# A change to a kernel

A Trainium2 kernel in raw Bass. Each change is traced through the code before it is run; then its result is given, and at the end why.

## The inputs

From the reference program:

~~~python
D_MODEL = 1024
BATCH = 1
SEQ = 512
DEPTH = 1
GRID_W = 64
CTX_LEN = 256
MLA_HEADS = 8
QK_NOPE = 64
QK_ROPE = 32
QK_DIM = QK_NOPE + QK_ROPE
V_DIM = 64
Q_LORA = 384
KV_LORA = 256
ROPE_THETA = 10000.0
Q_BLOCK = 128
F_GROUPS = 4
F_GROUP_DIM = 128
D_F = F_GROUPS * F_GROUP_DIM
OFF_Q = 0
OFF_KV = OFF_Q + Q_LORA
OFF_KPE = OFF_KV + KV_LORA
OFF_F = OFF_KPE + QK_ROPE
OFF_GA = OFF_F + D_F
OFF_GB = OFF_GA + D_MODEL
N_IN = OFF_GB + D_MODEL
N_EXPERTS = 16
D_EXPERT = 512
CAPACITY_FACTOR = 2
EPS = 1e-6
LRU_HEADS = 16
LRU_HEAD_DIM = 64
D_LRU = LRU_HEADS * LRU_HEAD_DIM
SC_GROUPS = 8
SC_GROUP_DIM = 64
D_SC = SC_GROUPS * SC_GROUP_DIM
D_MIX = D_LRU + D_SC
D_IN = 2 * D_LRU + 3 * D_SC
LRU_CONV_WIDTH = 4
SC_CONV_WIDTH = 3
RG_C = 8.0
D_FF = 3 * D_MODEL
FFN_CONV_WIDTH = 3
_drawn_inputs = setup_inputs
def setup_inputs(seed=0):
    out = dict(first_inputs(seed))
    for name, value in second_inputs(seed + 1).items():
        if name != "x":
            out[name + "_2"] = value
    return out
def setup_inputs(seed=0):
    import zlib
    import numpy as np
    out = dict(_drawn_inputs(seed))
    spreads = {}
    factors = {'ctx': 5.746,
     'c_ctx': 4.001,
     'b_mod': 3.425,
     'norm1_g': 8.0,
     'q_a_norm_g': 8.0,
     'kv_a_norm_g': 8.0,
     'w_q_up': 3.367,
     'q_norm_g': 8.0,
     'k_norm_g': 8.0,
     'norm2_g': 7.982,
     'norm1_g_2': 3.651,
     'lru_ba_2': 64.0,
     'lru_bx_2': 64.0,
     'norm2_g_2': 22.408,
     'final_g_2': 7.484,
     'lru_conv_b_2': 8.0}
    for name, (base, spread) in spreads.items():
        noise = np.random.default_rng([zlib.crc32(name.encode()), seed]).standard_normal(out[name].shape)
        drawn = base * np.exp(spread * noise) if base else spread * noise
        out[name] = __import__('jax').numpy.asarray(drawn.astype(out[name].dtype))
    for name, factor in factors.items():
        out[name] = (out[name] * factor).astype(out[name].dtype)
    return out
~~~

## The kernel

This version passes the check below. Parts that the changes do not touch are left out, as marked.

~~~python
import concourse.bass as bass
from concourse import mybir
from contextlib import ExitStack
F32 = mybir.dt.float32
F32R = mybir.dt.float32r
I32 = mybir.dt.int32
U32 = mybir.dt.uint32
ALU = mybir.AluOpType
ACT = mybir.ActivationFunctionType
AX = mybir.AxisListType
P = 128
T = 512
TC = 256
TK = T + TC
D = 1024
KD = D // P
EPS = 1e-6
# ... lines 18 to 25 left out
TT = T // P
# ... lines 27 to 30 left out
PAIRS = NE // 2
# ... lines 32 to 34 left out
FF = 3072 // P
QUARTERS = 4
FQ = FF // QUARTERS
# ... lines 38 to 44 left out
B = 128
# ... lines 46 to 48 left out
FH = T // 2
HH = H // 2
QW = HH * QK
# ... lines 52 to 71 left out
        self.at = {}
    def add(self, *name):
        assert name not in self.at, name
        self.at[name] = len(self.at)
# ... lines 76 to 82 left out
        self.bank, self.freed, self.prev = [], [], []
# ... lines 84 to 117 left out
def raw_chunks():
# ... lines 119 to 123 left out
    for name, k, split in SECTIONS:
        if name == "mod_b":
            continue
# ... lines 127 to 133 left out
RAW_OF_RAW = [n for n, (s, _) in enumerate(CHUNKS) if not s]
RAW_OF_SPLIT = [n for n, (s, _) in enumerate(CHUNKS) if s]
SPLIT0 = {s: section_start(s, True) for s, _, sp in SECTIONS if sp}
RAW_N = {s: sum(k for _, k, _ in SECTIONS[:i]) for i, (s, _, _) in enumerate(SECTIONS)}
# ... lines 138 to 148 left out
def split_steps():
# ... lines 150 to 187 left out
    for q in range(QUARTERS):
        for i in range(FQ):
# ... lines 190 to 192 left out
RES2 = 2 * KD + PAIRS * KD
PRE_Q = 2 * KD + QL + KL
PRE_SC = PRE_Q + KD
PRE_FF = PRE_SC + SC + LRU
GATES_AFTER = {3: (0,), 4: (1, 2), 5: (3,), 6: (4,), 7: (5,)}
GATES_LAST = (6, 7)
X_BANKS = (3, 4, 0, 1, 6, 0, 1, 6)
R_BANKS = (2, 2, 3, 2, 2, 2, 2, 3)
# ... lines 201 to 208 stand in the diff
    s1 = SPLIT0["s1"]
    p.add("ssqx_rows", by="act", bank=6)
    p.add("ssq_x", by=("rcol_done", 1), bank=5)
    for g in range(4):
        p.add("rows", g, by="act", bank=6)
# ... lines 214 to 217 left out
    p.add("ssq_cc", by=("rcol_done", 2), bank=7)
# ... lines 219 to 228 left out
    p.add("ssq_c", by=("rcol_done", 3))
# ... lines 230 to 245 left out
    for half in range(2):
# ... lines 247 to 257 left out
    def four_o(j, bank=None):
        p.add("four_o", j, by=("resid_done", j + 1), split=blocks(s1, S1_FO[j], NF), bank=bank)
# ... lines 260 to 304 left out
    for t, half in X_TOK[2:4]:
        p.add("x_tok", t, half, by="act")
    p.add("aff_t", bank=7)
    for t, half in X_TOK[4:]:
# ... lines 309 to 334 left out
        for half in range(2):
# ... lines 336 to 360 left out
    for j in range(KD):
        p.add("mix_o", j, by=("resid_done", RES2 + j + 1), split=blocks(SPLIT0["w_out_2"], j * 12 * B, 12),
# ... lines 363 to 365 left out
    for q in range(QUARTERS):
        for i in range(FQ):
            p.add("ff_g", q, i, by=("accg_done", q * FQ + i + 1), split=blocks(w, (q * 144 + i * 16) * B, 8))
            p.add("ff_u", q, i, by=("accu_done", q * FQ + i + 1), split=blocks(w, (q * 144 + i * 16 + 8) * B, 8))
        for j in range(KD):
            p.add("ff_o", q, j, by=("resid_done", RES2 + (1 + q) * KD + j + 1), split=blocks(w, (q * 144 + 96 + j * 6) * B, 6))
    return p
PLAN = make_plan()
TILE = PLAN.tiles
# ... lines 375 to 389 left out
FFN_TILES = 2 * FQ + KD
FFN_CHUNKS = 9
def build(nc, stream, cols_d, x_d, ctx_d, router_d, wab_d, rope_d, rope_t_d, rot_d, dftc_d, ident_d, iota_d, xt_d, out):
    with ExitStack() as ctx:
        base = 16512
        def at(name, kb, shape, dt=F32):
            return nc.alloc_sbuf_tensor_at(name, shape, dt, offset=base + int(kb * 1024))
        def sem(name):
            return ctx.enter_context(nc.semaphore(name))
# ... lines 399 to 402 left out
        R = 80
        x1 = at("x1", R + 96, [P, KD, T])
# ... lines 405 to 407 left out
        ident = at("ident", R + 125.25, [P, P])
# ... lines 409 to 412 left out
        def part(off, n):
            return small[:, off:off + n]
        a1, a1c, a2 = part(0, 8), part(8, 8), part(16, 8)
        eps, csil = part(24, 1), part(32, 16)
        nc8, c8 = part(64, 8), part(72, 8)
        sp_z, sp_s, sp_s2, sp_p = part(80, 8), part(88, 8), part(96, 8), part(104, 8)
# ... lines 419 to 424 stand in the diff
        hc_lo = at("hc_lo", R + 40, [P, KD, TC], F32R)
        x0 = at("x0", R + 48, [P, KD, T])
        c0 = at("c0", R + 64, [P, KD, TC])
        sq_x0 = at("sq_x0", R + 72, [P, KD, T])
        sq_c0 = at("sq_c0", R + 88, [P, KD, TC])
        pre = at("pre", R + 96, [P, 2, T])
        mod_in = [at(f"mod_in{i}", R + kb, [P, KD, 2 * P]) for i, kb in enumerate((0, 16, 8, 24, 32, 40, 72, 80))]
# ... lines 432 to 461 left out
        four_sin = at("four_sin", R + 76, [P, 2, FH])
# ... lines 463 to 468 left out
        k_tok = [at(f"k_tok{t}", R + kb, [P, H, QK]) for t, kb in enumerate((104, 107, 110, 28, 12, 15))]
# ... lines 470 to 477 left out
        probs = [at(f"probs{k}", R + kb, [P, T]) for k, kb in enumerate((92, 94, 96, 32, 42, 44))]
# ... lines 479 to 492 left out
        sq_acc3 = at("sq_acc3", R + 88, [P, T])
        router_g = at("router_g", R + 88, [P, KD, 32])
        lg_sb = at("lg_sb", R + 90, [P, T])
        xg = at("xg", R + 32, [P, 4, D])
        tokid = at("tokid", R + 126.5 + 184 / 256, [P, TT, 2], F32R)
        ids = at("ids", R + 126.5 + 192 / 256, [P, PAIRS], U32)
        h2t = at("h2t", R + 56, [P, TT, D])
# ... lines 500 to 502 left out
        ye_hi = at("ye_hi", R + 72, [P, 2, D], F32R)
        ye_lo = at("ye_lo", R + 80, [P, 2, D], F32R)
# ... lines 505 to 537 left out
        ylru_lo = at("ylru_lo", R + 64, [P, LRU, T], F32R)
        ff_hi = at("ff_hi", R + 48, [P, FQ, T], F32R)
        ff_lo = at("ff_lo", R + 60, [P, FQ, T], F32R)
        acc_g = at("acc_g", R + 0, [P, 2, T])
        acc_u = at("acc_u", R + 4, [P, 2, T])
        ff_gl = at("ff_gl", R + 8, [P, 2, T])
# ... lines 544 to 550 stand in the diff
        psum = nc.alloc_psum_tensor("psum", [P, 8, T], F32)
        first_pre = psum[:, PLAN.bank[TILE["rows", 0]], :]
        raw_full = [sem(f"raw_full{i}") for i in range(NRAW)]
        ex_full = [sem(f"ex_full{i}") for i in range(NEX)]
        ex_used = sem("ex_used")
# ... lines 556 to 562 left out
        tile_full = sem("tile_full")
# ... lines 564 to 580 left out
        sq_done = sem("sq_done")
        sq_added = sem("sq_added")
        group_summed = sem("group_summed")
        rows_copied = sem("rows_copied")
        cols_done = sem("cols_done")
        pre_done = sem("pre_done")
        act_seq = sem("act_seq")
        dve_seq = sem("dve_seq")
# ... lines 589 to 600 left out
        resid_done = sem("resid_done")
        router_g_done = sem("router_g_done")
        rcol_done = sem("rcol_done")
# ... lines 604 to 625 left out
        v_ready = sem("v_ready")
        mult_done = sem("mult_done")
        glu_done = sem("glu_done")
        acc_done = sem("acc_done")
        accg_done = sem("accg_done")
# ... lines 631 to 636 stand in the diff
        out_done = sem("out_done")
        z_done = sem("z_done")
        gl_in = sem("gl_in")
        lru_i_done = sem("lru_i_done")
        gl_done = sem("gl_done")
        ffz_done = sem("ffz_done")
        freeing = {"act": freed_act, "dve": freed_dve, "lo_done": lo_done, "resid_done": resid_done,
# ... lines 644 to 646 left out
                   "rcol_done": rcol_done, "lru_b_done": lru_b_done}
        block = ctx.enter_context(nc.Block())
        def col(name, j=0, n=1):
            return cols[:, COLS[name] + j:COLS[name] + j + n]
        def bank(*name):
            return psum[:, PLAN.bank[TILE[name]], :]
        def full(eng, *name):
            eng.wait_ge(tile_full, TILE[name] + 1)
        @block.sync
        def _(sp):
            sp.dma_start(cols[:], cols_d).then_inc(cols_in, 16)
            def load(n, slot):
                sp.dma_start(raw[:, slot, :], stream[n, :, :]).then_inc(raw_full[slot], 16)
            for i in range(4):
                sp.dma_start(x0[:, 2 * i:2 * i + 2, :], x_d[:, 2 * i:2 * i + 2, :]).then_inc(x_in[i], 16)
            sp.dma_start(ident[:], ident_d).then_inc(ident_in, 16)
            def load_mod(i):
                sp.dma_start(mod_in[i][:], stream[len(CHUNKS) + PAIRS * EX_CHUNKS + i, :, :]
# ... lines 665 to 672 left out
            sp.wait_ge(tile_full, TILE["ssqx_rows"] + 1)
            load_mod(6)
            load_mod(7)
            sp.dma_start(c0[:], ctx_d).then_inc(ctx_in, 16)
            load(3, 3)
            sp.dma_start(dftc[:], dftc_d).then_inc(consts_in, 16)
            sp.dma_start(iota[:], iota_d).then_inc(consts_in, 16)
            sp.dma_start(router[:], router_d).then_inc(consts_in, 16)
            sp.dma_start(rotm[:], rot_d).then_inc(consts_in, 16)
            sp.dma_start(rope_cs[NOPE:QK, :, :], rope_d).then_inc(consts_in, 16)
            sp.dma_start(rope_t[:], rope_t_d).then_inc(consts_in, 16)
            def refill(n):
                split, k = CHUNKS[n - NRAW]
                if split:
                    sp.wait_ge(w_lo_done, k + 1)
                else:
                    sp.wait_ge(macc_done, k + 1)
# ... lines 690 to 692 left out
            def load_ex(m):
                sp.dma_start(ex(m), stream[len(CHUNKS) + m, :, :]).then_inc(ex_full[m % NEX], 16)
            for i, m in enumerate(EX_FIRST[:-1]):
                if i < NRAW:
                    sp.wait_ge(w_lo_done, CHUNKS[RING_EX - NRAW + i][1] + 1)
                elif i < NRAW + 2 * NHL:
                    sp.wait_ge(tile_full, LAST["split", LAST_SPLIT - NHL + (i - NRAW) // 2] + 1)
                else:
                    sp.wait_ge(tile_full, TILE["merged", KD - 1] + 1)
                load_ex(m)
            for t, half in X_TOK:
                w = slice(half * T, half * T + T)
                sp.wait_ge(freed_act, PLAN.freed_count(TILE["x_tok", t, half]))
                sp.dma_start(xt_d[t * P:(t + 1) * P, w], h2t[:, t, w]).then_inc(xt_in, 16)
            sp.wait_ge(xt_in, 16 * len(X_TOK))
            sp.wait_ge(gathered[0], 16)
            load_ex(EX_FIRST[-1])
            def load_next(n):
                sp.wait_ge(ex_used, last_in(n % NRAW) + 1)
                load(n, n % NRAW)
            for m in range(NEX, PAIRS * EX_CHUNKS):
                if m == PAIRS * EX_CHUNKS - 2:
                    load_next(RING_EX)
                sp.wait_ge(ex_used, m - NEX + 1)
                load_ex(m)
            for n in range(RING_EX + 1, RING_EX + NRAW):
# ... lines 719 to 732 stand in the diff
            nc.gpsimd.memset(ones[:], 1.0).then_inc(ones_done, 1)
            for s in range(2):
                if s == 0:
                    pool.wait_ge(w_hi_first, 1)
                else:
                    pool.wait_ge(w_hi_done, 1)
                w = slice(s * CH // 2, (s + 1) * CH // 2)
                nc.gpsimd.tensor_tensor(w_lo[:, 0, w], raw[:, 0, w], w_hi[:, 0, w].bitcast(F32), ALU.subtract)\
                    .then_inc(w_lo_first if s == 0 else w_lo_done, 1)
            def lo(c, slot, raw_slot):
# ... lines 743 to 745 left out
                if c == LAST_SPLIT + 1:
                    pool.wait_ge(lo_done, SPLITS["g", KD - 1] + 1)
                    w = slice(0, CH // 2)
                    nc.gpsimd.tensor_tensor(w_lo[:, slot, w], raw[:, raw_slot, w], w_hi[:, slot, w].bitcast(F32),
                                            ALU.subtract).then_inc(w_lo_half, 1)
                    w = slice(CH // 2, CH)
# ... lines 752 to 756 left out
            def gather_tokens():
                pool.wait_ge(xt_in, 16 * len(X_TOK))
                for i in range(PAIRS):
                    pool.wait_ge(ids_done, i + 1)
                    if i >= 4:
                        pool.wait_ge(tile_full, TILE["xe", i - 4, 1] + 1)
# ... lines 763 to 765 left out
            def add_probs(h):
                if h >= 2:
                    pool.wait_ge(tile_full, TILE["sums", h // 2 - 1] + 1)
                acc = psums[h % 2]
                for k in range(1, KT if h < H - 1 else KT - 1):
# ... lines 771 to 773 left out
                    nc.gpsimd.tensor_tensor(acc[:], probs[0][:] if k == 1 else acc[:], probs[k][:], ALU.add)\
# ... lines 775 to 783 left out
        def _(pe):
            mm = nc.tensor.matmul
            seen = [0]
            def open_tile(*name):
                t = TILE[name]
                prev = PLAN.prev[t]
                if prev is not None:
                    pe.wait_ge(freeing[PLAN.freed[prev][0]], PLAN.freed_count(prev))
                return psum[:, PLAN.bank[t], :]
            def weights(base, off, width):
# ... lines 794 to 802 left out
                elif c + 1 > seen[0]:
# ... lines 804 to 806 left out
            def mm3(o, w, x, start, stop):
                mm(o, w[0], x[0], start=start, stop=False)
                mm(o, w[0], x[1], start=False, stop=False)
                return mm(o, w[1], x[0], start=False, stop=stop)
            def done(ins):
                ins.then_inc(tile_full, 1)
# ... lines 813 to 842 left out
            def columns(o, at, src, tiles, rows=P, start=True, stop=True):
                for t in range(tiles):
                    last = mm(o[:, at + t:at + t + 1], src[:, t * P:(t + 1) * P], one[0:rows, :],
                              start=start and t == 0, stop=stop, skip_group_check=True)
                return last
# ... lines 848 to 853 left out
            def wait_rcol():
                rcols[0] += 1
                pe.wait_ge(rcol_done, rcols[0])
# ... lines 857 to 866 left out
            for j in range(KD):
                pe.wait_ge(sq_done, j // 2 + 1)
# ... lines 869 to 898 left out
            for k in range(KD):
                for i in range(QL + KL):
# ... lines 901 to 907 left out
                    if k == 5 and i == 2:
                        o = open_tile("ssqc_rows")
                        pe.wait_ge(sq_done, 5)
# ... lines 911 to 954 left out
            for g in range(NF + 1):
                if g < NF:
                    pe.wait_ge(lo_done, SPLITS["f", g] + 1)
                    for half in range(2):
                        o = open_tile("f_ch", g, half)
                        for t in range(2):
                            tok = slice((2 * half + t) * P, (2 * half + t + 1) * P)
# ... lines 962 to 981 left out
            for half in range(2):
                for t in range(TT):
                    o = open_tile("uq", half, t)
                    tok = slice(t * P, t * P + P)
# ... lines 986 to 1008 left out
            def token_rows(o, t, off):
                tok = slice(t * P, t * P + P)
# ... lines 1011 to 1077 left out
            for h in range(H):
                b = h % 2
                for k in range(KT):
# ... lines 1081 to 1084 left out
                    tok = slice(k * P, k * P + P)
# ... lines 1086 to 1105 left out
            added = [0]
            def acc_columns(acc):
                added[0] += KD - 2
                pe.wait_ge(sq_added, added[0])
                columns(psum[:, 7, :], 0, acc[:], TT, stop=False)
            def last_columns(norm, buf, slots):
                pe.wait_ge(sq_done, SQ0 + (norm + 1) * KD)
                columns(psum[:, 7, :], 0, buf[:, (KD - 2) % slots, :], TT, start=False).then_inc(cols_done, 1)
            def group_squares(b):
                for i in range(4):
                    pe.wait_ge(sq_done, SQ0 + KD + 4 * b + i + 1)
                    last = mm(psum[32 * i:32 * i + 32, 6, :], ones[:, 0:32], sq_8[:, 4 * b + i, :], start=b == 0, stop=b == 1)
                last.then_inc(group_summed, 1)
            def group_columns():
# ... lines 1120 to 1122 left out
                last.then_inc(cols_done, 1)
            def rstd_rows():
                wait_rcol()
                broadcast(psum[:, 6, :], 0, TT).then_inc(bc_full, 1)
# ... lines 1127 to 1131 left out
            def logit_rows(b):
                pe.wait_ge(resid_done, KD + 4 * b + 4)
# ... lines 1134 to 1234 left out
            for i in range(PAIRS):
# ... lines 1236 to 1263 left out
                for k in range(FE):
                    last = nc.tensor.transpose(o[:, k * P:(k + 1) * P], act_r[:, k * P:(k + 1) * P], ident[:])
# ... lines 1266 to 1280 left out
            def gates(j):
                o_r, o_i = open_tile("lru_r", j), open_tile("lru_i", j)
                pe.wait_ge(conv_done, j + 1)
                for s in range(2):
                    a, b = slice(s * HD, s * HD + HD), slice((1 - s) * HD, (1 - s) * HD + HD)
                    last_r = mm(o_r[a, :], wab[a, 0, j, :], conv_u[a, j % 3, :], start=True, stop=True)
                    if s == 1:
                        done(last_r)
                    last_i = mm(o_i[b, :], wab[a, 1, j, :], conv_u[a, j % 3, :], start=True, stop=True)
# ... lines 1290 to 1301 left out
            project_two((open_tile("lru_x", 0), open_tile("lru_x", 1)),
                        lambda i, k: weights(w2, (i * KD + k) * B, B), bx, SPLITS["g", 0], behind=sums_behind)
# ... lines 1304 to 1306 left out
            project_two((open_tile("lru_x", 2),), lambda i, k: weights(w2, (2 * KD + k) * B, B), bx, SPLITS["g", 0],
                        behind=rows_behind)
# ... lines 1309 to 1316 left out
            for j in range(SC):
                for i, name in enumerate(("sc_c", "sc_x", "sc_b")):
# ... lines 1319 to 1332 left out
            def bank_free(q, t):
                t -= 5
                if t < 0 and isinstance(q, int) and q == 0:
                    prev = PLAN.prev[FFN0 + t + 5]
                    pe.wait_ge(freeing[PLAN.freed[prev][0]], PLAN.freed_count(prev))
                elif t < 0:
                    pe.wait_ge(resid_done, q * KD + RES2 + t + KD + 1)
                elif t < 2 * FQ:
# ... lines 1341 to 1347 stand in the diff
                    if c + 1 > got[0]:
                        pe.wait_ge(w_lo_done, q * FFN_CHUNKS + ffc + c + 1)
                        got[0] = c + 1
                    return w_hi[:, (ffc + c) % NHL, o:o + B], w_lo[:, (ffc + c) % NHL, o:o + B]
                bank_free(q, 0)
                bank_free(q, 1)
                project_two((psum[:, 0, :], psum[:, 1, :]), lambda i, k: ww((i * KD + k) * B), bx, SPLITS["g2", 0])
                behind(1)
                for t in range(2, FFN_TILES):
                    if t == 2 * FQ:
                        bank_free(q, t)
                        bank_free(q, t + 1)
                        for k in range(FQ):
                            pe.wait_ge(lo_done, q * FQ + SPLITS["ff", 0, k] + 1)
                            for i in range(2):
                                last = mm3(psum[:, (t + i) % 5, :], ww((2 * FQ * KD + i * FQ + k) * B),
                                           (ff_hi[:, k, :], ff_lo[:, k, :]), k == 0, k == FQ - 1)
                                if k == FQ - 1:
                                    done(last)
# ... lines 1367 to 1372 stand in the diff
                        for k in range(KD):
                            last = mm3(o, ww((t * KD + k) * B), bx(k), k == 0, k == KD - 1)
                    else:
                        j = t - 2 * FQ
                        for k in range(FQ):
                            last = mm3(o, ww((2 * FQ * KD + j * FQ + k) * B), (ff_hi[:, k, :], ff_lo[:, k, :]),
                                       k == 0, k == FQ - 1)
                    done(last)
                    behind(t)
            def norm_behind(t):
                if t == 1:
                    acc_columns(sq_acc2)
                    last_columns(2, sq_2, 4)
                if t == 2:
                    rstd_rows()
# ... lines 1388 to 1415 stand in the diff
            A = nc.scalar.activation
            nsplit = [0]
            def split_weights(t):
                while 0 < nsplit[0] < NSPLIT and SPLIT_DUE[nsplit[0]] <= t:
                    c = nsplit[0]
                    n = RAW_OF_SPLIT[c]
                    if SPLIT_DUE[c]:
                        act.wait_ge(tile_full, SPLIT_DUE[c])
# ... lines 1424 to 1426 left out
                    A(w_hi[:, c % NHL, :], raw[:, n % NRAW, :], ACT.Copy).then_inc(w_hi_done, 1)
# ... lines 1428 to 1432 left out
            def hi(dst, src, **kw):
                A(dst, src, ACT.Identity if "bias" in kw else ACT.Copy, **kw).then_inc(hi_done, 1)
            pres = [0]
            def hi_of_pre(dst, src, **kw):
                pres[0] += 1
                act.wait_ge(pre_done, pres[0])
                hi(dst, src, **kw)
            act.wait_ge(cols_in, 16)
            A(csil, col("cond", 0, 16), ACT.Silu)
            act.wait_ge(cpad_zero, 1)
            A(cpad[:, :, 0:2], col("cond", 0, 16).rearrange("p (k c) -> p k c", c=2), ACT.Silu).then_inc(silu_done, 1)
            for i in range(4):
                act.wait_ge(x_in[i], 16)
                A(sq_x0[:, 2 * i:2 * i + 2, :], x0[:, 2 * i:2 * i + 2, :], ACT.Square).then_inc(sq_done, 1)
            def rows_copy(g):
# ... lines 1448 to 1450 left out
                A(mod_rows[:, g % 2, :], o, ACT.Copy).then_inc(freed_act, 1)
            def h_hi_part(j):
                hi_of_pre(h_hi[:, j, :], first_pre if j == 0 else pre[:, j % 2, :], bias=mod[:, j, 0:1])
            A(sum_x[:], take("ssqx_rows"), ACT.Copy).then_inc(freed_act, 1)
            for g in range(4):
                if g == 3:
                    act.wait_ge(ctx_in, 16)
                    A(sq_c0[:], c0[:], ACT.Square).then_inc(sq_done, 1)
                rows_copy(g)
                if g == 0:
                    act.wait_ge(raw_full[0], 16)
                    A(w_hi[:, 0, 0:CH // 2], raw[:, 0, 0:CH // 2], ACT.Copy).then_inc(w_hi_first, 1)
                for j in range(2 * g, 2 * g + 2):
                    h_hi_part(j)
                    if j == 0:
                        A(w_hi[:, 0, CH // 2:CH], raw[:, 0, CH // 2:CH], ACT.Copy).then_inc(w_hi_done, 1)
                        nsplit[0] += 1
            A(sum_c[:], take("ssqc_rows")[:, 0:TC], ACT.Copy).then_inc(freed_act, 1)
            for j in range(KD):
                hi_of_pre(hc_hi[:, j, :], pre[:, j % 2, 0:TC], bias=mod[:, j, 1:2])
            act.wait_ge(consts_in, 16 * 6)
            A(dftc_hi[:], dftc[:], ACT.Copy).then_inc(act_seq, 1)
            def square(dst, src):
                A(dst, src, ACT.Square).then_inc(sq_done, 1)
# ... lines 1475 to 1479 left out
            for s in range(2):
                w = slice(T, TK) if s else slice(0, T)
                A(sqk[NOPE:QK, w], take("kpe", s)[0:ROPE, 0:w.stop - w.start], ACT.Square).then_inc(act_seq, 1)
# ... lines 1483 to 1490 left out
            for g in range(NF + 1):
# ... lines 1492 to 1499 left out
                if g >= 1:
                    A(four_sin[:, g % 2, :], take("four_s", g - 1)[:, 0:FH], ACT.Copy).then_inc(freed_act, 1)
# ... lines 1502 to 1504 left out
            for half in range(2):
                for t in range(TT):
# ... lines 1507 to 1510 left out
                    A(sqs_q[:, n % 2, :], o[:, 0:QW], ACT.Square).then_inc(qsq_done, 1)
# ... lines 1512 to 1518 left out
            for t in range(KT):
# ... lines 1520 to 1522 left out
                A(sqs_k[:, t % 2, :], o, ACT.Square).then_inc(ksq_done, 1)
            for t in range(KT):
                A(v[:, t, :], take("v", t), ACT.Copy).then_inc(freed_act, 1)
# ... lines 1526 to 1534 left out
            def max_row(h):
                A(q_hi[h % 2][QK:QK + 1, :], take("mx_row", h)[0:1, :], ACT.Copy, scale=-1.0).then_inc(freed_act, 1)
            def output(h):
                act.wait_ge(o_full, h + 1)
                r0 = (h % 2) * VD
                A(att[r0:r0 + VD, h // 2, :], psum[VD - r0:2 * VD - r0, 6 + h % 2, :], ACT.Copy).then_inc(o_raw, 1)
            def output_sums(j):
# ... lines 1542 to 1544 left out
                A(rs[:], o, ACT.Copy).then_inc(freed_act, 1)
# ... lines 1546 to 1549 left out
            for h in range(H):
# ... lines 1551 to 1555 left out
                for k in range(KT):
# ... lines 1557 to 1559 left out
                    A(probs[k][:], o, ACT.Exp, scale=QK ** -0.5).then_inc(freed_act, 1)
# ... lines 1561 to 1574 left out
            act.dma_start(x1[:], x_d).then_inc(x_again, 16)
# ... lines 1576 to 1581 left out
            added = [0]
            def residual_squares(names, buf, base, slots=2, part=None, acc=None):
                for j in range(KD):
                    if names is not None:
                        split_weights(TILE[names + (j,)])
                    act.wait_ge(resid_done, base + j + 1)
                    if part is not None:
                        hi(b_hi[:, j, :], x1[:, j, :], scale=col(part, j))
                    if acc is None:
                        dst = buf[:, j, :]
                    elif j == 0:
                        dst = acc[:]
                    else:
                        if j > slots:
                            act.wait_ge(sq_added, added[0] + j - slots)
                        dst = buf[:, (j - 1) % slots, :]
                    A(dst, x1[:, j, :], ACT.Square).then_inc(sq_done, 1)
                if acc is not None:
                    added[0] += KD - 2
                if names is not None:
                    split_weights(TILE[names + (KD - 1,)] + 1)
            residual_squares(("merged",), sq, KD, acc=sq_acc)
            A(lg_sb[:], take("lg_rows"), ACT.Copy).then_inc(rows_copied, 1)
# ... lines 1605 to 1607 left out
            A(sp_z, sp_z, ACT.Exp, scale=-1.0).then_inc(act_seq, 1)
            for t, half in X_TOK:
                o = take("x_tok", t, half)
                w = slice(half * T, half * T + T)
                A(h2t[:, t, w], o, ACT.Copy, scale=rcol[:, t:t + 1]).then_inc(freed_act, 1)
            def dispatched(i, u):
                o = take("xe", i, u)
                for j in range(4):
                    k = 4 * u + j
                    ins = A(xe[:, i % 2, k, :], o[:, j * P:(j + 1) * P], ACT.Identity, bias=mod[:, 3 * KD + k, 0:1],
                            scale=a2[:, k:k + 1])
# ... lines 1619 to 1638 left out
            def next_part(j):
                act.wait_ge(resid_done, RES2 - KD + j + 1)
                hi(b_hi[:, j, :], x1[:, j, :], scale=col("norm1_g_2", j))
            def next_square(j):
                A(sq_8[:, j, :], x1[:, j, :], ACT.Square).then_inc(sq_done, 1)
# ... lines 1644 to 1654 left out
            A(sum_rows[:], psum[:, 6, :], ACT.Copy).then_inc(rows_copied, 1)
            def lru_gates(j):
                A(lru_a[:, j, :], take("lru_r", j), ACT.Sigmoid, bias=col("lru_ba_2", j)).then_inc(freed_act, 1)
                o = take("lru_i", j)
                for s in range(2):
                    a, b = slice(s * HD, s * HD + HD), slice((1 - s) * HD, (1 - s) * HD + HD)
                    ins = A(lru_b[a, j, :], o[b, :], ACT.Sigmoid, bias=cols[a, COLS["lru_bx_2"] + j:COLS["lru_bx_2"] + j + 1])
                ins.then_inc(lru_i_done, 1)
                act.wait_ge(freed_act, PLAN.freed_count(TILE["lru_r", j]))
                A(lru_v[:, j, :], lru_a[:, j, :], ACT.Tanh, scale=c8[:, j:j + 1]).then_inc(av_done, 1)
            def lru_decay():
                for j in range(LRU):
                    A(lru_a[:, j, :], lru_a[:, j, :], ACT.Exp, scale=nc8[:, j:j + 1]).then_inc(act_seq, 1)
# ... lines 1668 to 1670 left out
                    A(a_sq[j % 2][:], lru_a[:, j, :], ACT.Square).then_inc(a_sq_done, 1)
                act.wait_ge(v_ready, LRU)
                for j in range(LRU):
                    A(lru_v[:, j, :], lru_v[:, j, :], ACT.Sqrt).then_inc(mult_done, 1)
# ... lines 1675 to 1700 left out
            residual_squares(("mix_o",), sq_2, RES2, 4, "norm2_g_2", sq_acc2)
            nc.scalar.preload_act_table(ACT.Gelu_apprx_tanh)
# ... lines 1703 to 1705 left out
            for q in range(QUARTERS):
                for i in range(FQ):
                    g = q * FQ + i
                    for half, name, acc in ((0, "ff_g", acc_g), (1, "ff_u", acc_u)):
# ... lines 1710 to 1715 left out
                        A(acc[:, g % 2, :], o, ACT.Copy, scale=wcol).then_inc(acc_done, 1)
                    act.wait_ge(accg_done, g + 1)
                    A(ff_gl[:, g % 2, :], acc_g[:, g % 2, :], ACT.Gelu_apprx_tanh).then_inc(glu_done, 1)
                    act.wait_ge(pre_done, pf + g + 1)
                    if i == 0 and q >= 1:
                        full(act, "ff_o", q - 1, KD - 1)
# ... lines 1722 to 1734 stand in the diff
            n = [0]
            def link(ins):
                n[0] += 1
                ins.then_inc(dve_seq, 1)
                dve.wait_ge(dve_seq, n[0])
            def pre_(ins):
                ins.then_inc(pre_done, 1)
            def lo(dst, src, hi_part, *name):
                dve.wait_ge(hi_done, SPLITS[name] + 1)
                return V.tensor_tensor(dst, src, hi_part.bitcast(F32), ALU.subtract)
# ... lines 1745 to 1749 left out
            V.memset(eps, EPS).then_inc(z_done, 1)
            def mod_evac(g):
                view = lambda t: t.rearrange("p (s m c) -> p s m c", s=2, c=2)
                b = col("b_mod", 0, 2 * KD).rearrange("p (s m) -> p s m", s=2)[:, :, 2 * g:2 * g + 2].unsqueeze(3)\
# ... lines 1754 to 1757 left out
            def mod_b_evac(k):
                m = 16 + 2 * k
                V.tensor_tensor(mod[:, m:m + 2, 0], take("mod_b", k)[:, 0:2], col("b_mod", m, 2), ALU.add)\
                    .then_inc(modb_done, 1)
            def modulation_b(c):
# ... lines 1763 to 1769 left out
                acc = psum[:, 7, c % 2 * 2 * B:(c % 2 + 1) * 2 * B].rearrange("p (m c) -> p m c", m=2)
                link(V.tensor_scalar(acc, w[:, :, 0, :], csil[:, 0:1], None, ALU.mult))
                for k in range(1, KD):
                    ins = V.scalar_tensor_tensor(out=acc if k < KD - 1 else macc[:, c % 4, :, :], in0=w[:, :, k, :],
                                                 scalar=csil[:, 2 * k:2 * k + 1], in1=acc, op0=ALU.mult, op1=ALU.add)
# ... lines 1775 to 1777 left out
            def inverse_norms(src, n, groups):
                v_, t, y = src[:, 32:32 + n], src[:, 48:48 + n], ny[:, 0:n]
                for a, m, scale in groups:
                    link(V.tensor_scalar(v_[:, a:a + m], src[:, a:a + m], scale, EPS, ALU.mult, ALU.add))
                newton(v_, t, y, rcol[:, 0:n]).then_inc(rcol_done, 1)
            def newton(v_, t, y, r):
                link(V.tensor_scalar(t.bitcast(I32), v_.bitcast(I32), 1, None, ALU.logical_shift_right))
                link(V.tensor_scalar(y.bitcast(I32), t.bitcast(I32), -1.0, float(0x5F3759DF), ALU.mult, ALU.add))
                for i in range(3):
                    link(V.scalar_tensor_tensor(out=t, in0=v_, scalar=-0.5, in1=y, op0=ALU.mult, op1=ALU.mult))
# ... lines 1788 to 1797 left out
            def mk0(src, a, r, w):
                def f(j):
                    if j >= 2:
                        dve.wait_ge(lo_done, SPLITS[w, j - 2] + 1)
                    elif w == "hc":
                        dve.wait_ge(lo_done, SPLITS["h", KD - 2 + j] + 1)
                    dst = first_pre if w == "h" and j == 0 else pre[:, j % 2, 0:src.shape[2]]
                    return V.scalar_tensor_tensor(out=dst, in0=src[:, j, :], scalar=a[:, j:j + 1],
                                                  in1=r, op0=ALU.mult, op1=ALU.mult)
                return f
            def lo0(dst, hi_t, i, w, width):
                def f(j):
                    dve.wait_ge(hi_done, SPLITS[w, j] + 1)
                    src = first_pre if w == "h" and j == 0 else pre[:, j % 2, 0:width]
# ... lines 1812 to 1829 left out
            for j in range(QL):
                o = take("cq", j)
                nsq += 1
                dve.wait_ge(sq_done, nsq)
                free(V.tensor_scalar(cqg[:, j, :], o, col("q_a_norm_g", j), None, ALU.mult))
            sums = [0]
            def latent_sum(dst, src):
                V.tensor_tensor(dst, dst, src, ALU.add).then_inc(latent_sums, 1)
# ... lines 1838 to 1841 left out
            for j in range(KL):
                o = take("ckv", j)
                nsq += 1
                dve.wait_ge(sq_done, nsq)
# ... lines 1846 to 1848 left out
            dve.wait_ge(sq_done, nsq + 1)
# ... lines 1850 to 1881 left out
            for g in range(NF + 1):
# ... lines 1883 to 1888 left out
                if g >= 1:
# ... lines 1890 to 1893 left out
                    V.tensor_tensor(y[:, T - 1:FH:-1], o[:, 1:FH], s[:, 1:FH], ALU.subtract).then_inc(four_done, 1)
# ... lines 1895 to 1900 left out
            def q_sums(half):
                v_ = bank("uq", half, 0)[:, QW:QW + TT * HH]
# ... lines 1903 to 1946 left out
            def four_gate(j):
                o = take("four_o", j)
                dve.wait_ge(freed_act, PLAN.freed_count(TILE["gb", j]))
                V.tensor_tensor(gbf[:, j, :], o, gbf[:, j, :], ALU.mult).then_inc(resid_done, 1)
# ... lines 1951 to 2039 left out
            def residual(j, name, base, scale=None):
# ... lines 2041 to 2046 left out
                ins.then_inc(resid_done, 1)
            nrms, added = [0], [0]
            def add_square(norm, j, acc, buf, slots):
                if not 1 <= j < KD - 1:
                    return
                dve.wait_ge(sq_done, SQ0 + norm * KD + j + 1)
                V.tensor_tensor(acc[:], acc[:], buf[:, (j - 1) % slots, :], ALU.add).then_inc(sq_added, 1)
                added[0] += 1
                dve.wait_ge(sq_added, added[0])
            def inverse():
                nrms[0] += 1
                dve.wait_ge(cols_done, nrms[0])
                inverse_norms(psum[:, 7, :], TT, [(0, TT, 1.0 / D)])
            def rstd_rows():
                dve.wait_ge(bc_full, nrms[0] - 1)
# ... lines 2062 to 2065 left out
            def low_part(part, k, gain):
                dve.wait_ge(hi_done, SPLITS[part, k] + 1)
# ... lines 2068 to 2087 left out
            V.tensor_copy(tokid[:].rearrange("p t c -> p (t c)"), col("tok", 0, 2 * TT))
            V.tensor_tensor_scan(tri[:], ones[:], ident[:], 0.0, ALU.mult, ALU.add).then_inc(tri_done, 1)
# ... lines 2090 to 2093 left out
            dve.wait_ge(rcol_done, 4)
# ... lines 2095 to 2104 left out
            for r in range(CAP // 8):
                src = o if r == 0 else work[:]
# ... lines 2107 to 2144 left out
            def pair_rows(i):
                V.tensor_copy(pair_r[:, i % 2, :].rearrange("p (e c) -> p e c", e=2),
                              ident[0:NE, 2 * i:2 * i + 2].unsqueeze(2).to_broadcast([NE, 2, CAP])).then_inc(pair_done, 1)
# ... lines 2148 to 2235 left out
            for j in range(SC):
# ... lines 2237 to 2246 left out
                tap = lambda k: col("sc_conv_w_2", k * SC + j)
# ... lines 2248 to 2275 left out
            residual_parts(("mix_o",), RES2, "norm2_g_2", "g2", lambda j: None,
                           lambda k: add_square(2, k, sq_acc2, sq_2, 4))
            inverse()
            rstd = rstd_kept()
            cw = COLS["ffn_conv_w_2"]
            for q in range(QUARTERS):
                for i in range(FQ + 1):
                    if i < FQ:
                        g = q * FQ + i
                        for half, name, acc in ((0, "ff_g", acc_g), (1, "ff_u", acc_u)):
# ... lines 2286 to 2289 left out
                            a = acc[:, g % 2, :]
# ... lines 2291 to 2297 left out
                        if g >= 2:
                            p = SPLITS["ff", (g - 2) // FQ, (g - 2) % FQ]
                            dve.wait_ge(lo_done, p + 1)
                        pre_(V.tensor_tensor(ff_pre[:, g % 2, :], acc_u[:, g % 2, :], ff_gl[:, g % 2, :], ALU.mult))
                    if i >= 1:
# ... lines 2303 to 2321 stand in the diff
    from concourse.bass_utils import run_bass_kernel_spmd as run
    a = {k: np.ascontiguousarray(v) for k, v in inputs.items()}
    f = np.float32
    def tiles(w, m=B):
        k, n = w.shape
        return w.reshape(k // P, P, n // m, m).transpose(1, 2, 0, 3).reshape(P, -1)
# ... lines 2328 to 2337 left out
    dft = rows(np.concatenate([np.cos(ang[:, :FH + 1]), -np.sin(ang[:, 1:FH])], axis=1).astype(f))
# ... lines 2339 to 2344 left out
    for axis, pos in enumerate((tt // 64, tt % 64)):
# ... lines 2346 to 2363 left out
    mod_a = [w_mod[k * P:(k + 1) * P, base + q * 2 * P:base + (q + 1) * 2 * P]
             for q in range(4) for base in (0, D) for k in range(KD)]
# ... lines 2366 to 2380 left out
    for half in range(2):
# ... lines 2382 to 2385 left out
    def paired(ws, i, n, col):
        return [ws[2 * i + s][k * P:(k + 1) * P, col:col + T] for k in range(n) for s in range(2)]
# ... lines 2388 to 2449 left out
~~~

## The check

Each version is built for the chip and then run in the instruction-level simulator with its race detector on. The run must end, and the outputs must be finite and agree with the reference within bounds. A version can fail by a data race, a semaphore race, a deadlock, NaN or inf, wrong values, a read of memory that it has not written, or a refusal by the build. The simulator fills memory that was never written with NaN and refuses most reads of bytes that still belong to an earlier tile.

## Change 1, to the kernel above

~~~diff
--- before.py
+++ after.py
@@ -201,8 +201,10 @@
 I_BANKS = (5, 7, 4, 3, 5, 7, 0, 1)
 SQ0 = 5 + QL + KL + 1
 X_TOK = [(t, half) for t in range(TT) for half in range(2)]
-Y_TILES = [(half, t) for half in range(2) for t in range(TT)]
-Y_BANKS = (5, 6, 0, 1, 2, 3, 4, 5)
+Y_TILES = [(t, half) for t in range(TT) for half in range(2)]
+Y_BANKS = (0, 2, 1, 3, 4, 0, 5, 1)
+LAST_BANKS = (4, 5)
+SUM_BANKS = (7, 6)
 BEHIND_YE, BEHIND_GATE, BEHIND_UP, BEHIND_ACT = (0, 1, 2), (3, 4), (5, 6), (7,)
 def make_plan():
     p = Plan()
@@ -419,6 +421,7 @@
         mx2, mxq, gcol = part(112, 8), part(120, 4), part(128, 8)
         ny, rcol, kpe_s = part(136, 10), part(146, 10), part(156, KT)
         shift_r = part(168, NE)
+        root = part(208, TT)
         h_hi = at("h_hi", R + 0, [P, KD, T], F32R)
         h_lo = at("h_lo", R + 16, [P, KD, T], F32R)
         hc_hi = at("hc_hi", R + 32, [P, KD, TC], F32R)
@@ -544,7 +547,8 @@
         ff_pre = at("ff_pre", R + 12, [P, 2, T])
         sq_last = at("sq_last", R + 80, [P, 4, T])
         y_out = at("y_out", R + 16, [P, TT, D])
-        diag_g = at("diag_g", R + 112, [P, KD, P])
+        diag_g = at("diag_g", R + 112, [P, P])
+        x_gain = at("x_gain", R + 32, [P, KD - 1, T])
         def ex(m):
             s = EX_SLOT[m % NEX]
             return ex_ring[:, s, :] if s < NEX - 1 else ex_last[:]
@@ -631,6 +635,8 @@
         accu_done = sem("accu_done")
         sp_done = sem("sp_done")
         diag_done = sem("diag_done")
+        x_gain_done = sem("x_gain_done")
+        root_done = sem("root_done")
         y_full = sem("y_full")
         y_act = sem("y_act")
         y_dve = sem("y_dve")
@@ -719,14 +725,11 @@
                 load_next(n)
             for n in range(RING_EX + NRAW, len(CHUNKS)):
                 refill(n)
-            for n, (half, t) in enumerate(Y_TILES):
-                if n % 2 == 0:
-                    sp.wait_ge(y_act, n // 2 + 1)
-                else:
-                    sp.wait_ge(y_dve, n // 2 + 1)
-                w = slice(half * T, half * T + T)
-                sp.dma_start(out[:, t, w], y_out[:, t, w]).then_inc(out_done, 16)
-            sp.wait_ge(out_done, 16 * len(Y_TILES))
+            for t in range(TT):
+                sp.wait_ge(y_act, t + 1)
+                sp.wait_ge(y_dve, t + 1)
+                sp.dma_start(out[:, t, :], y_out[:, t, :]).then_inc(out_done, 16)
+            sp.wait_ge(out_done, 16 * TT)
         @block.gpsimd
         def _(pool):
             nc.gpsimd.memset(cpad[:], 0.0).then_inc(cpad_zero, 1)
@@ -1341,7 +1344,7 @@
                     pe.wait_ge((accg_done, accu_done)[t % 2], q * FQ + t // 2 + 1)
                 else:
                     pe.wait_ge(resid_done, q * KD + RES2 + KD + t - 2 * FQ + 1)
-            def quarter(q, behind=lambda t: None):
+            def quarter(q, behind=lambda t: None, last_half=None):
                 got = [0]
                 def ww(off):
                     c, o = off // CH, off % CH
@@ -1367,6 +1370,18 @@
                         continue
                     if t == 2 * FQ + 1:
                         continue
+                    if t == FFN_TILES - 1 and last_half is not None:
+                        for s in range(2):
+                            if s == 0:
+                                bank_free(q, t)
+                            for k in range(FQ):
+                                tok = slice(s * FH, s * FH + FH)
+                                last = mm3(psum[:, LAST_BANKS[s], 0:FH], ww((2 * FQ * KD + (KD - 1) * FQ + k) * B),
+                                           (ff_hi[:, k, tok], ff_lo[:, k, tok]), k == 0, k == FQ - 1)
+                                if k == FQ - 1:
+                                    done(last)
+                                last_half(s, k)
+                        continue
                     bank_free(q, t)
                     o = psum[:, t % 5, :]
                     if t < 2 * FQ:
@@ -1388,28 +1403,45 @@
             quarter(0, norm_behind)
             with pe.Fori(1, QUARTERS - 1) as q:
                 quarter(q)
-            quarter(QUARTERS - 1)
-            acc_columns(sq_acc3)
             def token_tile(n):
-                half, t = Y_TILES[n]
+                t, half = Y_TILES[n]
                 o = psum[:, Y_BANKS[n], :]
+                pe.wait_ge(x_gain_done, KD - 1 if half else 4)
+                if half:
+                    pe.wait_ge(resid_done, RES2 + 5 * KD + t // 2)
                 if n == 2:
-                    pe.wait_ge(resid_done, RES2 + 4 * KD + 4)
-                elif n == 3:
                     pe.wait_ge(resid_done, RES2 + 4 * KD + 5)
-                elif n == 4:
-                    pe.wait_ge(resid_done, RES2 + 5 * KD)
-                elif n == 7:
-                    pe.wait_ge(y_act, 1)
+                if n >= 6 or n == 4:
+                    pe.wait_ge(resid_done, RES2 + 5 * KD + (n >= 6))
+                if n in (5, 7):
+                    pe.wait_ge(y_act, (n - 3) // 2)
                 for k in range(4):
-                    last = mm(o[:, k * P:(k + 1) * P], x1[:, half * 4 + k, t * P:(t + 1) * P], diag_g[:, half * 4 + k, :],
-                              start=True, stop=True)
+                    w, tok, j = slice(k * P, (k + 1) * P), slice(t * P, (t + 1) * P), half * 4 + k
+                    if j < KD - 1:
+                        last = nc.tensor.transpose(o[:, w], x_gain[:, j, tok], ident[:])
+                    else:
+                        last = mm(o[:, w], x1[:, j, tok], diag_g[:], start=True, stop=True)
                 last.then_inc(y_full, 1)
-            pe.wait_ge(diag_done, KD)
-            pe.wait_ge(resid_done, RES2 + 4 * KD + 4)
-            token_tile(0)
-            last_columns(3, sq_last, 4)
-            for n in range(1, len(Y_TILES)):
+            def half_columns(s):
+                tok = slice(s * FH, s * FH + FH)
+                o = psum[:, SUM_BANKS[s], :]
+                columns(o, 0, sq_acc3[:, tok], 2, stop=False)
+                pe.wait_ge(sq_done, SQ0 + 4 * KD + s)
+                columns(o, 0, sq_last[:, (KD - 2) % 4, tok], 2, start=False).then_inc(cols_done, 1)
+            def last_half(s, k):
+                if s == 0 and k == FQ - 1:
+                    pe.wait_ge(diag_done, 1)
+                    for n in (0, 2):
+                        token_tile(n)
+                if s == 1 and k == 3:
+                    added[0] += KD - 2
+                    pe.wait_ge(sq_added, added[0])
+                    half_columns(0)
+            quarter(QUARTERS - 1, last_half=last_half)
+            for n in (1, 3, 4):
+                token_tile(n)
+            half_columns(1)
+            for n in (6, 5, 7):
                 token_tile(n)
         @block.scalar
         def _(act):
@@ -1722,13 +1754,35 @@
                     hi(ff_hi[:, i, :], ff_pre[:, g % 2, :])
                 for j in range(KD):
                     split_weights(TILE["ff_o", q, j])
-            residual_squares(None, sq_last, RES2 + 4 * KD, 4, acc=sq_acc3)
-            act.wait_ge(rcol_done, 7)
-            for n in range(0, len(Y_TILES), 2):
-                half, t = Y_TILES[n]
-                act.wait_ge(y_full, n + 1)
-                A(y_out[:, t, half * T:half * T + T], psum[:, Y_BANKS[n], :], ACT.Copy, scale=rcol[:, t:t + 1])\
-                    .then_inc(y_act, 1)
+            nc.scalar.preload_act_table(ACT.Sqrt)
+            for j in range(KD - 1):
+                act.wait_ge(resid_done, RES2 + 4 * KD + j + 1)
+                if j > 4:
+                    act.wait_ge(sq_added, added[0] + j - 4)
+                A(sq_acc3[:] if j == 0 else sq_last[:, (j - 1) % 4, :], x1[:, j, :], ACT.Square).then_inc(sq_done, 1)
+                A(x_gain[:, j, :], x1[:, j, :], ACT.Copy, scale=col("final_g_2", j)).then_inc(x_gain_done, 1)
+            def last_square(s):
+                tok = slice(s * FH, s * FH + FH)
+                act.wait_ge(resid_done, RES2 + 5 * KD + s)
+                if s == 0:
+                    act.wait_ge(sq_added, added[0] + KD - 1 - 4)
+                A(sq_last[:, (KD - 2) % 4, tok], x1[:, KD - 1, tok], ACT.Square).then_inc(sq_done, 1)
+            def square_root(s):
+                act.wait_ge(cols_done, 4 + s)
+                A(root[:, 2 * s:2 * s + 2], psum[:, SUM_BANKS[s], 0:2], ACT.Sqrt, scale=1.0 / D, bias=eps)\
+                    .then_inc(root_done, 1)
+            def first_half(t):
+                act.wait_ge(rcol_done, 7 + t // 2)
+                act.wait_ge(y_full, (1, 2, 5, 6)[t])
+                A(y_out[:, t, 0:T], psum[:, Y_BANKS[2 * t], :], ACT.Copy, scale=rcol[:, t:t + 1]).then_inc(y_act, 1)
+            last_square(0)
+            square_root(0)
+            first_half(0)
+            last_square(1)
+            first_half(1)
+            square_root(1)
+            first_half(2)
+            first_half(3)
         @block.vector
         def _(dve):
             V = nc.vector
@@ -2303,19 +2357,41 @@
                         g = q * FQ + i - 1
                         lo(ff_lo[:, i - 1, :], ff_pre[:, g % 2, :], ff_hi[:, i - 1, :], "ff", q, i - 1).then_inc(lo_done, 1)
                 if q == 0:
-                    for j in range(KD):
-                        V.tensor_scalar(diag_g[:, j, :], ident[:], col("final_g_2", j), None, ALU.mult).then_inc(diag_done, 1)
-                for j in range(KD):
+                    V.tensor_scalar(diag_g[:], ident[:], col("final_g_2", KD - 1), None, ALU.mult).then_inc(diag_done, 1)
+                for j in range(KD if q < QUARTERS - 1 else KD - 1):
                     residual(j, ("ff_o", q, j), RES2 + (1 + q) * KD)
                     if q == QUARTERS - 1:
                         add_square(3, j, sq_acc3, sq_last, 4)
-            inverse()
-            dve.wait_ge(rcol_done, 7)
-            for n in range(1, len(Y_TILES), 2):
-                half, t = Y_TILES[n]
-                dve.wait_ge(y_full, n + 1)
-                V.tensor_scalar(y_out[:, t, half * T:half * T + T], psum[:, Y_BANKS[n], :], rcol[:, t:t + 1], None, ALU.mult)\
+            def half_residual(s):
+                dve.wait_ge(tile_full, TILE["ff_o", QUARTERS - 1, KD - 1] + 1 + s)
+                tok = slice(s * FH, s * FH + FH)
+                V.tensor_tensor(x1[:, KD - 1, tok], psum[:, LAST_BANKS[s], 0:FH], x1[:, KD - 1, tok], ALU.add)\
+                    .then_inc(resid_done, 1)
+            def half_inverse(s):
+                nrms[0] += 1
+                dve.wait_ge(cols_done, nrms[0])
+                src = psum[:, SUM_BANKS[s], :]
+                v_, t_, y = src[:, 32:34], src[:, 48:50], ny[:, 2 * s:2 * s + 2]
+                dve.wait_ge(root_done, s + 1)
+                V.tensor_scalar(v_, src[:, 0:2], 1.0 / D, EPS, ALU.mult, ALU.add)
+                link(V.reciprocal(y, root[:, 2 * s:2 * s + 2]))
+                link(V.scalar_tensor_tensor(out=t_, in0=v_, scalar=-0.5, in1=y, op0=ALU.mult, op1=ALU.mult))
+                link(V.tensor_tensor(t_, t_, y, ALU.mult))
+                V.scalar_tensor_tensor(out=rcol[:, 2 * s:2 * s + 2], in0=t_, scalar=1.5, in1=y, op0=ALU.add, op1=ALU.mult)\
+                    .then_inc(rcol_done, 1)
+            def second_half(t):
+                dve.wait_ge(rcol_done, 7 + t // 2)
+                dve.wait_ge(y_full, (3, 4, 7, 8)[t])
+                V.tensor_scalar(y_out[:, t, T:D], psum[:, Y_BANKS[2 * t + 1], :], rcol[:, t:t + 1], None, ALU.mult)\
                     .then_inc(y_dve, 1)
+            half_residual(0)
+            half_inverse(0)
+            half_residual(1)
+            second_half(0)
+            second_half(1)
+            half_inverse(1)
+            second_half(2)
+            second_half(3)
 def kernel(**inputs):
     import numpy as np
     import concourse.bacc as bacc
~~~

### Trace

Step 1. The hunks in order.
- Tables: Y_TILES becomes (t, half), with a new Y_BANKS, LAST_BANKS (4, 5) and SUM_BANKS (7, 6).
- `root = part(208, TT)`: four words of `small`.
- diag_g shrinks to [P, P]; x_gain is [P, 7, 512] at R+32.
- New semaphores x_gain_done and root_done.
- SP: four output DMAs, each after y_act and y_dve reach t+1.
- PE `quarter`: last_half splits ff_o(3,7) into two 256-column halves in banks 4 and 5.
- PE tail: token tiles by transpose, half_columns per half.
- ACT tail: squares, x_gain, two square roots, first halves of y_out.
- DVE: one diag, half residuals, half inverses, second halves.

Step 2. Space. x_gain takes 7*512*4 = 14336 bytes, R+32 to R+46. y_out ends at R+32, ff_hi starts at R+48, sq_last sits at R+80, x1 at R+96. Does anything live still sit in R+32..46? The FFN operand behind `bx` has left-out offsets. The first x_gain write waits `resid_done` RES2+33, which follows the ff_o(3,0) tile, and PE has by then completed every ff_g and ff_u matmul, since the Trainium skill's TensorE page says matmuls complete in program order. So even an operand lying there would be dead.

Step 3. `root`. If `small` starts at R+126.5, as the tokid offset suggests, words 208..211 end at 16512+211456+848 = 228816 bytes, under 229376. Tokid covers words 184..191 and ids 192..199, so neither overlaps. The width of `small` and any owner of later words are in left-out lines. This stays unconfirmed.

Step 4. Residual counts. For q=3, j=0..6 bring resid_done to RES2+33..RES2+39. half_residual(0) makes RES2+40 and half_residual(1) makes RES2+41. Its wait is `TILE["ff_o", QUARTERS - 1, KD - 1] + 1 + s`. PE calls done once per half, so s=0 meets the usual count and s=1 the extra one. last_square(s) waits RES2+40+s: matching.

Step 5. Bank 4 and bank 5 for the split tile. bank_free(3,19) takes t=14 and waits q*KD+RES2+KD+3 = RES2+35, the reader of ff_o j=2, which was t=14 in bank 4. Bank 5 has no bank_free. FFN tiles use t%5, so its last user is before the FFN. Readers of that era precede, on DVE or ACT, the mix residual and square increments that PE has waited on by quarter 3 (resid_done past RES2+35, and sq_done in last_columns(2)). Ordered.

Step 6. Token tile banks. ff_o j=3..7 used banks 0,1,2,3,4.
- n=0, bank 0: x_gain_done>=4 implies ACT saw RES2+36, the reader of j=3.
- n=2, bank 1: waits RES2+4*KD+5 = RES2+37, j=4.
- n=1, bank 2 and n=3, bank 3: half=1, t//2=0, wait RES2+40, past j=5 and j=6 (38, 39).
- n=4, bank 4: waits RES2+40, half_residual(0)'s read.
- n=6, bank 5: waits RES2+41, half_residual(1)'s read.
- n=5, bank 0: y_act>=1, ACT's first_half(0). n=7, bank 1: y_act>=2, first_half(1).
Every reuse has its own wait.

Step 7. Does a tile read x data too soon? Half 0 needs x_gain 0..3, count 4. Half 1 needs x_gain 4..6, count 7, plus x1[:,7] for its token half: RES2+40 for t=0,1 and RES2+41 for t=2,3. FH=256, so tokens 0..255 are half 0. Correct. diag_done>=1 matches the single increment, and only j=7 uses diag_g.

Step 8. y_full. PE order is 0,2,1,3,4,6,5,7, so counts 1..8 fall in that order. ACT takes n=0,2,4,6 at (1,2,5,6); DVE takes n=1,3,5,7 at (3,4,7,8). Both tuples agree. y_act and y_dve rise in t order, so SP's t+1 is right; the final wait of 64 equals four DMAs of 16.

Step 9. Squares. j=0 writes sq_acc3; j=1..6 write slots 0,1,2,3,0,1. j=5 waits one add, j=6 two. last_square uses slot 2, last held by j=3, and waits three adds: `added[0] + KD - 1 - 4` = +3. DVE add_square runs for j=1..6, six adds, and PE's `added[0] += KD - 2` waits for six. sq_done goes SQ0+25..31, then 32 and 33; half_columns waits SQ0+32+s. Agreed.

Step 10. Column sums. In half_columns the first matmul has start=True at column 0 and clears the bank's bits; column 1 then overwrites, and the second call adds to both. No other group opens in bank 7 or 6 in between. Could bank 6 still be read for the kept rstd? Any such reads on DVE precede the RES2+40 increment in order. After cols_done 4+s, ACT reads columns 0:2 and DVE touches the bank only after root_done s+1, so the engines do not meet in a bank. nrms was 3, so half_inverse waits 4 and then 5, as ACT does.

Step 11. half_inverse arithmetic and ordering. y = 1/root, t = -0.5*v*y*y, result (t+1.5)*y: one Newton step for v^-0.5. The unlinked write of v_ is a suspicion: its reader comes two instructions later, after link waits for the reciprocal's completion. The VectorE page says a next op that is not linked can read stale data, but names both an intervening op and a semaphore as removing it; both are present, in a FIFO engine. Each op has at most one PSUM tensor input, and outputs are fp32. rcol_done reaches 7, then 8, and readers wait 7+t//2.

Step 12. ACT operands. Sqrt takes a PSUM input, immediate scale and bias=eps; eps is memset by DVE at its start, and ACT has since waited on many later DVE increments. Copy with a [P,1] scale already has the form `scale=wcol`. Table: the preload follows the last Gelu on ACT.

Step 13. Cycles. PE s=0, then tiles 0 and 2, need only x_gain 4 and RES2+37, from tiles already issued. half_columns(0) needs last_square(0), hence half_residual(0), hence only the s=0 done. DVE half_inverse(0) needs that and root_done 1. PE finishes s=1 unaided, so half_residual(1) runs. ACT last_square(1) follows first_half(0), which needs rcol 7 and y_full 1. half_columns(1) comes after tiles 1,3,4, which need RES2+40; DVE second_half(0), (1) need y_full 3, 4, so half_inverse(1) is reached. square_root(1) follows first_half(1), and tiles 5 and 7 find y_act 1 and 2. No loop closes.

Step 14. Forecast. No fault was found in printed lines. The riskiest new access is PE writing bank 0 for n=5 over tile 0, closed by `pe.wait_ge(y_act, (n - 3) // 2)`; the remaining doubt is the unseen width of `small` for `root`. The version is expected to pass.

Verdict before the run: it passes the check (chance of passing: 85 in 100).

### Result

The version passed the check. It also gave the right result on a Trainium2 chip.

## Why change 1 passed

A near version failed with a data race:

~~~text
PsumBankConflict: PSUM bank conflict (core 0): Activation READ(psum) and the earlier DVE WRITE(psum) both use PSUM bank 7, partitions 0-31, and nothing orders them: the earlier instruction is DVE instruction #1231 and engine Activation is only synchronized with DVE instructions through #1230.
[cut]
~~~

From that version to this one:

~~~diff
--- before.py
+++ after.py
@@ -2373,6 +2373,6 @@
                 src = psum[:, SUM_BANKS[s], :]
                 v_, t_, y = src[:, 32:34], src[:, 48:50], ny[:, 2 * s:2 * s + 2]
-                link(V.tensor_scalar(v_, src[:, 0:2], 1.0 / D, EPS, ALU.mult, ALU.add))
                 dve.wait_ge(root_done, s + 1)
+                V.tensor_scalar(v_, src[:, 0:2], 1.0 / D, EPS, ALU.mult, ALU.add)
                 link(V.reciprocal(y, root[:, 2 * s:2 * s + 2]))
                 link(V.scalar_tensor_tensor(out=t_, in0=v_, scalar=-0.5, in1=y, op0=ALU.mult, op1=ALU.mult))
~~~

The easiest break is in the sum banks. After `half_columns(s)` raises `cols_done`, two engines want the same bank. ACT's `square_root` reads `psum[:, SUM_BANKS[s], 0:2]`, and DVE's `half_inverse` reads columns 0:2 and writes `v_` in columns 32:34. Both wait on the same count, 4 + s, which orders neither against the other.

What orders them is `dve.wait_ge(root_done, s + 1)`. It stands before `V.tensor_scalar(v_, ...)`, and ACT's Sqrt itself carries `.then_inc(root_done, 1)`. DVE therefore enters the bank only after ACT has left it.

The near version wrote `v_` before that wait. Its message names an Activation read and DVE write #1231 in bank 7, with Activation synchronized only through #1230. Bank 7 is `SUM_BANKS[0]`, so the pair is likely `square_root(0)` and the first `v_` write. Disjoint columns do not help: the PSUM page of the Trainium skill makes ACT and DVE collide per bank and 32-partition quadrant. That rule, together with the message, decides the case.

The write lost its `link`. Its reader comes after the linked reciprocal, which supplies both an intervening op and a semaphore wait. The near version on a chip: not run.

The trace in hindsight. Step 10 decided it: "DVE touches the bank only after root_done s+1", exactly what the near version lacked; step 11 closed the unlinked `v_` write. Step 13 is false in "need only x_gain 4 and RES2+37": tiles 0 and 2 also wait `diag_done` 1, which DVE raises at q == 0, so no cycle arises. It is also false in "PE finishes s=1 unaided": `last_half(1, 3)` runs `half_columns(0)` inside the s=1 half, so PE waits there for DVE's six adds on `sq_added` and for ACT's `last_square(0)` on `sq_done`; these need nothing later than the s=0 half, so still no loop closes. Step 14 ranked bank 0's reuse for n=5 as riskiest; the near run points to bank 7. Step 3 left the width of `small` open, and the passing build and run settle that doubt. Step 5's earlier readers of bank 5 and step 10's reads for the kept rstd in bank 6 and its count of 3 for `nrms` rest partly on left-out lines.

To carry over. When a change gives two engines work on one PSUM bank after the same semaphore count, check that one engine's first access, reads and disjoint columns included, waits on the other's completion.
